# A change to a kernel

A Trainium2 kernel in Tile. Each change is traced through the code before it is run; then its result is given, and at the end why.

## The inputs

From the reference program:

~~~python
D_MODEL = 1024
BATCH = 1
SEQ = 512
DEPTH = 2
GRID_W = 64
CTX_LEN = 256
N_EVEN = (DEPTH + 1) // 2
N_ODD = DEPTH // 2
EPS = 1e-6
CHUNK = 128
D_A = D_MODEL
A_GROUPS = 8
A_GROUP_DIM = D_A // A_GROUPS
D_B = D_MODEL
HYENA_ORDER = 2
SHORT_CONV = 3
FILTER_EMB = 33
FILTER_BANDS = (FILTER_EMB - 1) // 2
FILTER_HIDDEN = 64
DECAY_TARGET = 1e-2
FAST_DECAY_PCT = 0.3
SLOW_DECAY_PCT = 1.5
MIN_DECAY = math.log(DECAY_TARGET) / SLOW_DECAY_PCT
MAX_DECAY = math.log(DECAY_TARGET) / FAST_DECAY_PCT
D_IN_EVEN = 2 * D_A + (HYENA_ORDER + 1) * D_B
HEAD_DIM = 128
N_HEADS = D_MODEL // HEAD_DIM
N_KV_HEADS = 2
GQA_GROUP = N_HEADS // N_KV_HEADS
Q_BLOCK = 128
ROPE_THETA = 10000.0
D_QKV = (N_HEADS + 2 * N_KV_HEADS) * HEAD_DIM
D_FF = ((8 * D_MODEL + 3 * 256 - 1) // (3 * 256)) * 256
kernel_name = 'hybrid_gmlp_hyena_gqa_prefix_dit'
_first_inputs = setup_inputs
_narrow_inputs = setup_inputs
~~~

The reference program's inputs, by name, type and shape:

~~~text
x: float32 [1, 512, 1024]
c: float32 [1, 1024]
ctx: float32 [1, 256, 1024]
c_ctx: float32 [1024]
mod_w: float32 [2, 1024, 6144]
mod_b: float32 [2, 6144]
norm1_g: float32 [2, 1024]
norm2_g: float32 [2, 1024]
ffn_w_gu: float32 [2, 1024, 5632]
ffn_w_down: float32 [2, 2816, 1024]
even_w_in: float32 [1, 1024, 5120]
gmlp_ln_g: float32 [1, 1024]
gmlp_ln_b: float32 [1, 1024]
gmlp_w_s: float32 [1, 8, 128, 128]
gmlp_b_s: float32 [1, 8, 128]
hyena_conv_w: float32 [1, 3, 3072]
hyena_conv_b: float32 [1, 3072]
hyena_f_w1: float32 [1, 33, 64]
hyena_f_b1: float32 [1, 64]
hyena_f_w2: float32 [1, 64, 64]
hyena_f_b2: float32 [1, 64]
hyena_f_w3: float32 [1, 64, 4096]
hyena_freq: float32 [1, 2, 64]
hyena_skip: float32 [1, 2, 1024]
even_w_out: float32 [1, 2048, 1024]
attn_w_qkv: float32 [1, 1024, 1536]
attn_q_g: float32 [1, 128]
attn_k_g: float32 [1, 128]
attn_w_o: float32 [1, 1024, 1024]
final_g: float32 [1024]
~~~

## The kernel

This version passes the check below. Parts that the changes do not touch are left out, as marked.

~~~python
import math
from contextlib import ExitStack, contextmanager
import numpy as np
import concourse.bass as bass
import concourse.tile as tile
from concourse import mybir
F32 = mybir.dt.float32
F32R = mybir.dt.float32r
AF = mybir.ActivationFunctionType
ALU = mybir.AluOpType
AX = mybir.AxisListType
P = 128
D = 1024
KT = D // P
NL, NC_ = 512, 256
T = NL + NC_
HP = 2000
NPS = (2, 4)
HF = 2000
NACT = 2
NE = 1
NFI = 2
TT = T // P
DFF = 2816
MAGIC = 12582912.0
EPS = 1e-6
LINE = 128
EDGE = 96
def _rne12(x):
    m, e = np.frexp(np.asarray(x, np.float64))
    return np.ldexp(np.rint(m * 4096.0) / 4096.0, e).astype(np.float32)
def _split(x):
    hi = _rne12(x)
    return hi, _rne12(x - hi.astype(np.float64))
def _perm(n):
    return np.concatenate([np.arange(0, n, 2), np.arange(1, n, 2)])
def _blk(a):
    r, c = a.shape
    return a.reshape(r // P, P, c).transpose(1, 0, 2)
def make_consts():
# ... lines 41 to 54 left out
    for n in (NL, NC_):
# ... lines 56 to 58 left out
        for mat in (np.cos(a), -np.sin(a)):
            for part in _split(_blk(mat).reshape(P, -1)):
                fl.append(part)
    out["k_filt"] = np.concatenate(fl, axis=1)
    f32 = np.float32
    zs, ts = [], []
    for n in (NL, NC_):
# ... lines 66 to 69 left out
        z = np.concatenate([t, np.cos(ang), -np.sin(ang)], axis=-1).astype(f32)
        zs.append(z[_perm(n)])
        ts.append(t[_perm(n)])
    z = np.concatenate(zs, 0).T
    out["k_z"] = np.zeros((97, T // 2), f32)
# ... lines 75 to 81 left out
    col = np.tile(np.arange(64), rows).astype(f32)
# ... lines 83 to 88 left out
class Builder:
    def __init__(self, tc, A, out, dbg=None):
        self.tc, self.nc, self.A, self.out, self.dbg = tc, tc.nc, A, out, dbg or {}
        self.n = 0
        self.filler, self.nfill, self.mp = iter(()), 1, None
        self.lined = set()
    def t(self, pool, shape, dt, tag, bufs=None):
        self.n += 1
        shape = list(shape)
        name = f"{tag}_{self.n}"
        if pool in self.lined:
            row = 4 * math.prod(shape[2:])
            n = shape[1]
            while n * row % LINE:
                n += 1
            if n != shape[1]:
                return pool.tile([shape[0], n, *shape[2:]], dt, tag=tag, name=name, bufs=bufs)[:, 0:shape[1]]
        return pool.tile(shape, dt, tag=tag, name=name, bufs=bufs)
    def dump(self, name, ap, view=lambda d: d):
        if name in self.dbg:
            self.nc.sync.dma_start(view(self.dbg[name]), ap)
    def behind(self, late, early):
        self.tc.add_manual_dep(late.ins, early.ins.name, mybir.DependencyInfo(mybir.DependencyClass.NoSync, mybir.DependencyReason.DATA), reason="behind")
    def mm3(self, outs, lh, ll, rhs, start, stop):
        mm = self.nc.tensor.matmul
        for o, (rh, _) in zip(outs, rhs):
            mm(o, lh, rh, start=start, stop=False)
        for o, (_, rl) in zip(outs, rhs):
            mm(o, lh, rl, start=False, stop=False)
        for o, (rh, _) in zip(outs, rhs):
            mm(o, ll, rh, start=False, stop=stop)
    def split(self, pool, src, shape, tag, hi_eng=None, bufs=None):
        hi = self.t(pool, shape, F32R, tag + "h", bufs)
        lo = self.t(pool, shape, F32R, tag + "l", bufs)
        (hi_eng or self.nc.scalar.copy)(hi, src)
        self.nc.vector.tensor_sub(lo, src, hi.bitcast(F32))
        return hi, lo
    def wload(self, src):
        a, b = src.shape[1:]
        self.fill(self.nfill)
        raw = self.t(self.wp, [P, a, b], F32, "raw", self.wbufs[0])
        self.nc.sync.dma_start(raw, src)
        hi = self.t(self.wp, [P, a, b], F32R, "whi", self.wbufs[1])
        lo = self.t(self.wp, [P, a, b], F32R, "wlo", self.wbufs[2])
        self.nc.scalar.copy(hi, raw)
        self.nc.vector.tensor_sub(lo, raw, hi.bitcast(F32))
        return hi, lo
    def wcols(self, w, c0, n):
        per = 1024 // n
        res = []
        for k in range(0, KT, per):
            src = w[k * P:(k + per) * P, c0:c0 + n].rearrange("(a p) b -> p a b", p=P)
            hi, lo = self.wload(src)
            res += [(hi[:, i, :], lo[:, i, :]) for i in range(per)]
        return res
    def psA(self):
        return self.t(self.pp, [P, 512], F32, "pp")
    def psN(self):
        return self.psB()
    def psB(self):
        return self.t(self.pc, [P, 512], F32, "pc")
    @contextmanager
    def weights(self, raw, hi, lo, side=None):
        with self.pool(f"wp{self.n}", side) as self.wp:
            self.wbufs = (raw, hi, lo)
            yield
    @contextmanager
    def psum(self):
        mk = lambda n, b: self.tc.tile_pool(name=n, bufs=b, space=bass.MemoryType.PSUM, reuse_waits="tile")
        with mk("pp", 4) as self.pp, mk("pc", 3) as self.pc, mk("pa", 1) as self.pa:
            yield
    @contextmanager
    def pool(self, name, side=None):
        with self.tc.tile_pool(name=name, bufs=1, side=side, reuse_waits="tile") as p:
            self.lined.add(p)
            yield p
    def build(self, upto=99):
        nc, tc = self.nc, self.tc
        with ExitStack() as es:
            self.base = es.enter_context(self.pool("base"))
            edge = es.enter_context(self.pool("edge", "right"))
            edge.tile([P, EDGE // 4], F32, tag="edge", name="edge", bufs=1)
            self.dr = es.enter_context(tc.tile_pool(name="dr", bufs=1, space=bass.MemoryType.DRAM))
# ... lines 172 to 224 left out
    def consts(self):
        nc, A = self.nc, self.A
        b = self.base
        self.eye = self.t(b, [P, P], F32, "eye")
        nc.sync.dma_start(self.eye, A["k_eye"])
# ... lines 230 to 242 left out
        self.negh = self.few[:, 0:8]
        nc.vector.memset(self.negh, -0.5)
        self.modT = [self.t(b, [P, 48, 2], F32, f"modT{l}") for l in range(2)]
        self.moddr = [self.t(self.dr, [2, 6 * D], F32, f"moddr{l}") for l in range(2)]
        self.first = self.adaln(0, 0)
    def prologue(self):
        nc, A = self.nc, self.A
        b = self.base
        pr = self.t(b, [P, P], F32, "pr")
        row = 0
        for name, n in (("norm1_g", 16), ("norm2_g", 16), ("hyena_conv_w", 72), ("hyena_conv_b", 24)):
            src = A[name]
            src = src.rearrange("o k f -> (o k f)") if len(src.shape) == 3 else src.rearrange("o f -> (o f)")
            nc.sync.dma_start(pr[row:row + n, :], src.rearrange("(a p) -> a p", p=P))
            row += n
        pt = self.psB()
        nc.tensor.transpose(pt[:, 0:P], pr, self.eye)
        self.pcol = self.t(b, [P, P], F32, "pcol")
        nc.vector.tensor_copy(self.pcol, pt[:, 0:P])
        self.AB = {}
    def adaln_steps(self, groups):
        for l, g in groups:
            yield from self.adaln(l, g)
    def fill(self, n=1):
        for _ in range(n):
            next(self.filler, None)
    def adaln(self, l, g):
        nc, A = self.nc, self.A
        ps = self.t(self.pa, [P, 512], F32, "pa")
        src = A["mod_w"][l, :, g * 2048:(g + 1) * 2048].rearrange("k (j f) -> k j f", f=512)
        for hlf in range(2):
            hs = slice(hlf * 256, (hlf + 1) * 256)
            for k in range(KT):
                raw = self.t(self.mp, [P, 4, 256], F32, "mod", 1) if self.mp else self.t(self.wp, [P, 4, 256], F32, "raw", self.wbufs[0])
                nc.sync.dma_start(raw, src[k * P:(k + 1) * P, :, hs])
                for j in range(4):
                    nc.tensor.matmul(ps[32 * j:32 * j + 32, hs], self.sc[:, k, :], raw[:, j, :],
                                     start=k == 0, stop=k == KT - 1, tile_position=(0, 32 * j))
                yield
        br = self.t(self.base, [P, 512], F32, "modb", 1)
        nc.gpsimd.memset(br, 0.0)
        src = A["mod_b"][l, g * 2048:(g + 1) * 2048].rearrange("(j f) -> j f", f=512)
        mr = self.t(self.base, [P, 512], F32, "modr", 1)
        for cnd in range(2):
            nc.sync.dma_start(br[cnd:P:32, :], src)
        nc.vector.tensor_add(mr, ps, br)
        pt = self.t(self.pa, [P, 512], F32, "pa")
        for i in range(4):
            nc.tensor.transpose(pt[:, i * P:(i + 1) * P], mr[:, i * P:(i + 1) * P], self.eye)
        dst = self.modT[l][:, g * 16:(g + 1) * 16, :].rearrange("p (j b) c -> p b j c", b=4)
        nc.vector.tensor_copy(dst, pt.rearrange("p (b j c) -> p b j c", b=4, c=32)[:, :, :, 0:2])
        for cnd in range(2):
            nc.sync.dma_start(self.moddr[l][cnd, g * 2048:(g + 1) * 2048].rearrange("(j f) -> j f", f=512), mr[cnd:P:32, :])
    def modcols(self, l, which):
        nc = self.nc
        m = self.modT[l]
        sh, sc = (0, 8) if which == 1 else (24, 32)
        a = self.t(self.base, [P, KT, 2], F32, f"A{l}{which}")
        gcol = self.pcol[:, (which - 1) * 16 + l * 8:(which - 1) * 16 + l * 8 + 8]
        nc.vector.scalar_tensor_tensor(a, m[:, sc:sc + 8, :], 1.0, gcol.unsqueeze(2).to_broadcast([P, KT, 2]), op0=ALU.add, op1=ALU.mult)
        return a, m[:, sh:sh + 8, :]
    def rstd(self, ss, n, eps):
        nc = self.nc
        nc.vector.tensor_scalar(ss, ss, 1.0 / n, eps, op0=ALU.mult, op1=ALU.add)
        return nc.gpsimd.tensor_tensor(ss, ss, self.negh[:, 0:ss.shape[1]], op=ALU.pow)
    def norm_hT(self, xs, l, which, hp, tag, yp, order=None):
        nc = self.nc
        n, sp = len(xs), self.sp
        big = [self.t(hp, [P, KT, n * P], F32R, tag + i) for i in "hl"]
        a, bb = self.modcols(l, which)
        for q in order or range(len(xs)):
            with self.tc.high_priority(offset=0):
                cnd, x = q // 4, xs[q]
                ss = self.t(sp, [P, 1], F32, "nss", 4)
                y = self.t(yp, [P, D], F32, "nxn", 2)
                junk = big[1][:, :, q * P:(q + 1) * P]
                nc.scalar.activation(junk, x.rearrange("p (f t) -> p f t", t=P), AF.Square, accum_out=ss)
                self.rstd(ss, D, EPS)
                nc.vector.tensor_scalar(y, x, ss, None, op0=ALU.mult)
                for f0 in (0, 4):
                    ps = self.psA() if l * 2 + which in NPS else self.psB()
                    h = self.t(sp, [P, 512], F32, "nh", 3).rearrange("p (a b) -> p a b", b=P)
                    for i in range(4):
                        nc.tensor.transpose(ps[:, i * P:(i + 1) * P], y[:, (f0 + i) * P:(f0 + i + 1) * P], self.eye)
                    for i in range(4):
                        o, s, sa, sb = h[:, i, :], ps[:, i * P:(i + 1) * P], a[:, f0 + i, cnd:cnd + 1], bb[:, f0 + i, cnd:cnd + 1]
                        if i < NACT:
                            nc.scalar.activation(o, s, AF.Identity, scale=sa, bias=sb)
                        else:
                            nc.vector.tensor_scalar(o, s, sa, sb, op0=ALU.mult, op1=ALU.add)
                    hi, lo = (t[:, f0:f0 + 4, q * P:(q + 1) * P] for t in big)
                    nc.scalar.copy(hi, h)
                    nc.vector.tensor_sub(lo, h, hi.bitcast(F32))
                    for i in range(4):
                        self.dump(f"{tag}{l}{which}", h[:, i, :], lambda d: d[(f0 + i) * P:(f0 + i + 1) * P, q * P:(q + 1) * P])
        return [tuple(t[:, f, :] for t in big) for f in range(KT)]
    def norm_in(self, xp, toks):
        nc, A = self.nc, self.A
        junk = self.big[0][0].rearrange("p a t -> p (a t)")[:, 0:D]
        for i in toks:
            x = self.t(xp, [P, D], F32, "x0", 3)
            src = A["x"][0, i * P:(i + 1) * P, :] if i < 4 else A["ctx"][0, (i - 4) * P:(i - 3) * P, :]
            nc.sync.dma_start(x, src)
            ss = self.few[:, 9 + i:10 + i]
            nc.scalar.activation(junk, x, AF.Square, accum_out=ss)
            self.rstd(ss, D, EPS)
            nc.vector.tensor_scalar(x, x, ss, None, op0=ALU.mult)
            for f0, eng in ((0, nc.scalar.copy), (4, nc.vector.tensor_copy)):
                ps = self.psA()
                for j in range(4):
                    nc.tensor.transpose(ps[:, j * P:(j + 1) * P], x[:, (f0 + j) * P:(f0 + j + 1) * P], self.eye)
                for j in range(0, 4, 2):
                    eng(self.xT[(f0 + j) // 2][:, :, i * P:(i + 1) * P], ps[:, j * P:(j + 2) * P].rearrange("p (a b) -> p a b", b=P))
    def norm_in_mod(self, fs):
        nc = self.nc
        if not fs.start:
            self.hT = []
            self.ab0 = self.modcols(0, 1)
        a, bb = self.ab0
        hs = []
        for f in range(fs.start, fs.stop):
            xT = self.xT[f // 2][:, f % 2, :]
            h = self.t(self.wp, [P, T], F32, "whi", self.wbufs[1])
            for c, sl in ((0, slice(0, NL)), (1, slice(NL, T))):
                if c == 0:
                    nc.vector.tensor_scalar(h[:, sl], xT[:, sl], a[:, f, c:c + 1], bb[:, f, c:c + 1], op0=ALU.mult, op1=ALU.add)
                else:
                    nc.scalar.activation(h[:, sl], xT[:, sl], AF.Identity, scale=a[:, f, c:c + 1], bias=bb[:, f, c:c + 1])
            hs.append(h)
        if fs.start:
            self.big.append([self.t(self.hp0, [P, 2, T], F32R, "hT", 8) for _ in "hl"])
        for f, h in zip(range(fs.start, fs.stop), hs):
            hi, lo = (x[:, f % 2, :] for x in self.big[f // 2])
            nc.scalar.copy(hi, h)
            nc.vector.tensor_sub(lo, h, hi.bitcast(F32))
            self.hT.append((hi, lo))
            self.dump("hT01", h, lambda d: d[f * P:(f + 1) * P, :])
    def sin_layer(self, sp, ps, bcol, fcol, outs):
        nc = self.nc
        w = T // 2
        u = self.t(sp, [P, w], F32, "su")
        k = self.t(sp, [P, w], F32, "sk")
        nc.vector.tensor_scalar(u, ps[:, 0:w], bcol, fcol, op0=ALU.add, op1=ALU.mult)
        nc.vector.tensor_scalar(k, u, 1.0 / (2 * math.pi), MAGIC, op0=ALU.mult, op1=ALU.add)
        nc.vector.tensor_scalar(k, k, MAGIC, None, op0=ALU.subtract)
        c1 = 6.28125
        c2 = float(np.float32(2 * math.pi - c1))
        for c in (c1, c2):
            nc.vector.scalar_tensor_tensor(u, k, -c, u, op0=ALU.mult, op1=ALU.add)
        lim = float(np.nextafter(np.float32(math.pi), np.float32(0)))
        nc.vector.tensor_scalar(u, u, lim, -lim, op0=ALU.min, op1=ALU.max)
        if len(outs) == 1:
            nc.scalar.activation(outs[0], u, AF.Sin)
        else:
            for i, out in enumerate(outs):
                nc.scalar.activation(out, u[i * 64:(i + 1) * 64, :], AF.Sin)
    def filter_hidden(self, fp):
# ... lines 400 to 417 left out
        with self.pool("filt0", "right") as f0:
# ... lines 419 to 440 left out
            H = self.t(f0, [P, T], F32, "fH")
# ... lines 442 to 472 left out
    def filter_taps(self, fp, o, cc, He, ones):
        nc, A = self.nc, self.A
        C = 256
# ... lines 476 to 489 left out
        for mt in (1, 2, 3, 0, 5, 4):
# ... lines 491 to 495 left out
            hf = self.t(fp, [P, 2, C], F32, "hf", 3)
            nc.vector.tensor_tensor(hf, ps.rearrange("p (e c) -> p e c", e=2), dec.unsqueeze(1).to_broadcast([P, 2, C]), op=ALU.mult)
            ab = self.t(fp, [P, C], F32, "ab", 3)
            ah = self.t(fp, [P, 2, C], F32, "ah", 1)
# ... lines 500 to 524 left out
        rn = self.rn[:, o * 8 + cc * 2:o * 8 + cc * 2 + 2, :]
        nc.vector.tensor_scalar(rn[:, :, 0:1], rr[:, :, 0:1], 1.0 / NL, None, op0=ALU.mult)
        nc.vector.tensor_scalar(rn[:, :, 1:2], rr[:, :, 1:2], 1.0 / NC_, None, op0=ALU.mult)
        return o, cc, hsp, snh, snl
    def filter_dft(self, fp, o, cc, hsp, snh, snl):
# ... lines 530 to 560 left out
    def project_fm(self, w, f):
        lat, cx = self.psA(), self.psA()
        for k in range(KT):
            wh, wl = w[k]
            h, l = self.hT[k]
            fs = slice(f * P, (f + 1) * P)
            self.mm3([lat, cx[:, 0:NC_]], wh[:, fs], wl[:, fs], [(h[:, 0:NL], l[:, 0:NL]), (h[:, NL:T], l[:, NL:T])], k == 0, k == KT - 1)
        return lat, cx
    def short_conv(self, pool, lat, cx, ft):
        nc = self.nc
        y = self.t(pool, [P, T], F32, "page", 6)
        tap = lambda k: self.pcol[:, 32 + k * 24 + ft:33 + k * 24 + ft]
        for ps, o, n in ((lat, 0, NL), (cx, NL, NC_)):
            nc.scalar.activation(y[:, o:o + n], ps[:, 0:n], AF.Identity, scale=tap(1), bias=self.pcol[:, 104 + ft:105 + ft])
            nc.vector.scalar_tensor_tensor(y[:, o + 1:o + n], ps[:, 0:n - 1], tap(0), y[:, o + 1:o + n], op0=ALU.mult, op1=ALU.add)
            nc.vector.scalar_tensor_tensor(y[:, o:o + n - 1], ps[:, 1:n], tap(2), y[:, o:o + n - 1], op0=ALU.mult, op1=ALU.add)
        return y
    @staticmethod
    def halves(page, seg):
        o, n = (0, NL) if seg == 0 else (NL, NC_)
        h = n // 2
        pos = page[:, o + h:o + n].rearrange("p (j two) -> p two j", two=2)
        rev = page[:, o:o + h].rearrange("p (j two) -> p two j", two=2)[:, ::-1, ::-1]
        return pos, rev
    def project_pages(self, pg, c2):
        pages = [[None] * 3 for _ in range(2)]
        for part in range(3):
            w = self.wcols(self.A["even_w_in"][0], 2048 + part * D + c2 * 256, 256)
            for i in range(2):
                pages[i][part] = self.short_conv(pg, *self.project_fm(w, i), part * 8 + c2 * 2 + i)
                self.dump("hb", pages[i][part], lambda d: d[part, c2 * 2 + i])
        return pages
    def load_dft(self, pool):
        kd = self.t(pool, [P, 6400], F32R, "kd")
        self.nc.gpsimd.dma_start(kd, self.A["k_dft"])
        lat = [kd[:, i * 512:(i + 1) * 512].rearrange("p (t k) -> p t k", t=2) for i in range(10)]
        cx = [kd[:, 5120 + i * 128:5120 + (i + 1) * 128].rearrange("p (t k) -> p t k", t=1) for i in range(10)]
        self.dft = [[(m[i], m[5 + i]) for i in range(5)] for m in (lat, cx)]
    def hyena(self, cp, pg, hp):
        for c2 in range(4):
            pages = self.project_pages(pg[c2 % 2], c2)
            if c2 == 3:
                big = [[self.t(hp, [P, 2, T], F32R, "hT", 8) for _ in "hl"] for _ in range(4)]
                ysu = [self.load_y([x[:, f % 2, :] for x in big[f // 2]], f) for f in range(8)]
            for i in range(2):
                with self.tc.high_priority(offset=HP):
                    self.long_convs(cp, c2 * 2 + i, *pages[i])
        return ysu
    def load_y(self, dst, f):
        nc = self.nc
        self.fill()
        raw = self.t(self.wp, [P, 1024], F32, "raw", self.wbufs[0])[:, 0:T]
        nc.sync.dma_start(raw, self.yu[f] if f < 8 else self.yz[f - 8])
        hi, lo = dst
        nc.scalar.copy(hi, raw)
        nc.vector.tensor_sub(lo, raw, hi.bitcast(F32))
        return hi, lo
    def long_convs(self, cp, ct, vb, x1, x2):
        nc = self.nc
        for o, gate in ((0, x1), (1, x2)):
# ... lines 621 to 636 left out
            xs = []
            for seg, (o_, n) in enumerate(((0, 4), (512, 2))):
                pt = self.psB()
                for b in range(n):
                    nc.tensor.transpose(pt[:, b * P:(b + 1) * P], sd[:, o_ + b * P:o_ + (b + 1) * P], self.eye)
                xs.append(self.split(cp, pt[:, 0:n * P], [P, n * P], f"X{seg}", bufs=1))
            npm = []
            for seg in range(2):
                nt = 2 if seg == 0 else 1
                h = nt * P
                K = self.dft[seg]
# ... lines 648 to 694 left out
                else:
                    if seg == 0:
                        z = self.t(cp, [P, T], F32, "zf")
                    dp, dm = self.halves(z, seg)
                nc.vector.scalar_tensor_tensor(dp, two(da), rn, gp, op0=ALU.mult, op1=ALU.mult)
                nc.vector.scalar_tensor_tensor(dm, two(sa), rn, gm, op0=ALU.mult, op1=ALU.mult)
                npm.append((dp, dm))
            pm = npm
        self.dump("z", z, lambda d: d[ct])
        nc.sync.dma_start(self.yz[ct], z)
    def project_tm(self, lhs, w, c0, toks, wk, tail=0):
        banks = [self.psA() if i < 4 else self.psB() for i in range(len(toks))]
        blocks = list(range(0, wk, 2))
        last = blocks[len(blocks) - tail:]
        def prod(ps, q, k, hi, lo):
            for a in range(2):
                h, l = lhs[k + a]
                ts = slice(q * P, (q + 1) * P)
                for i, (x, y) in enumerate(((h, hi), (l, hi), (h, lo))):
                    self.nc.tensor.matmul(ps, x[:, ts], y[:, a, :], start=k + a == 0 and i == 0, stop=k + a == wk - 1 and i == 2)
        load = lambda k: self.wload(w[k * P:(k + 2) * P, c0:c0 + 512].rearrange("(a p) b -> p a b", p=P))
        for k in blocks[:len(blocks) - tail]:
            hi, lo = load(k)
            for ps, q in zip(banks, toks):
                prod(ps, q, k, hi, lo)
        ws = [load(k) for k in last]
        for ps, q in zip(banks, toks):
            for k, (hi, lo) in zip(last, ws):
                prod(ps, q, k, hi, lo)
        return banks
    def gmlp(self, gp):
        nc, A = self.nc, self.A
# ... lines 727 to 741 left out
        for name, src in (("lng", A["gmlp_ln_g"][0]), ("lnb", A["gmlp_ln_b"][0]), ("bs", A["gmlp_b_s"][0].rearrange("g p -> (g p)"))):
            r = self.t(gp, [P, D], F32, name)
            nc.sync.dma_start(r, src.partition_broadcast(P))
            rows.append(r)
        v = [self.t(gp, [P, D], F32, "gv", TT) for _ in range(TT)]
        for cg in range(2):
            banks = self.project_tm(self.hT, A["even_w_in"][0], D + cg * 512, range(TT), KT, 0)
            for i, ps in enumerate(banks):
                nc.scalar.activation(v[i][:, cg * 512:(cg + 1) * 512], ps, AF.Gelu)
        with self.tc.high_priority(offset=HP):
            for i in range(TT):
# ... lines 753 to 764 left out
    def spatial_gate(self, gp, i, v, sv, ws, rows):
# ... lines 766 to 772 left out
        nc.vector.bn_aggr(mv, st)
        self.rstd(mv[:, 1:2], 1.0, 1e-5)
        nc.vector.tensor_scalar(v, v, mv[:, 0:1], mv[:, 1:2], op0=ALU.subtract, op1=ALU.mult)
        nc.vector.tensor_mul(v, v, lg)
        nc.vector.tensor_add(v, v, lb)
# ... lines 778 to 787 left out
    def gate_rows(self, pool, l, idx, n):
        res = []
        for c in range(n):
            g = self.t(pool, [P, D], F32, f"gate{c}", 1)
            self.nc.sync.dma_start(g, self.moddr[l][c, idx * D:(idx + 1) * D].partition_broadcast(P))
            res.append(g)
        return res
    def gated_add(self, pool, x, ps, gate, cg, eng=None):
        nc = self.nc
        cs = slice(cg * 512, (cg + 1) * 512)
        tmp = self.t(self.sp, [P, 512], F32, "nh", 3)
        return nc.vector.tensor_mul(tmp, ps, gate[:, cs]), (eng or nc.gpsimd).tensor_add(x[:, cs], x[:, cs], tmp)
    def mix_out(self, mp, yp, pg, xs, ys):
        nc, A = self.nc, self.A
# ... lines 802 to 804 left out
        class Lazy:
            def __getitem__(_, k):
                while k >= len(ys):
                    ys.append(self.load_y([place.pop(0) for _ in "hl"], len(ys)))
                return ys[k]
        gates = self.gate_rows(mp, 0, 2, 2)
        lazy = Lazy()
        for cg in range(2):
            banks = self.project_tm(lazy, A["even_w_out"][0], cg * 512, range(TT), 16, 2 * cg)
            if cg == 0:
                for i in range(TT):
                    src = A["x"][0, i * P:(i + 1) * P, :] if i < 4 else A["ctx"][0, (i - 4) * P:(i - 3) * P, :]
                    nc.sync.dma_start(xs[i], src)
            self.adds = [self.gated_add(mp, xs[i], ps, gates[i // 4], cg) for i, ps in enumerate(banks)]
        for i in range(TT):
            self.dump("xm0", xs[i], lambda d: d[i])
    def norm_pairs(self, xs, l, pairs, hp, tp):
        nc = self.nc
        big = [self.t(hp, [P, 7, 4, len(pairs) * P], F32R, "B" + i) for i in "hl"]
        a, bb = self.modcols(l, 2)
        sums = [self.t(tp, [P, 4, P], F32, "tt", 3) for _ in range(3)]
        for j, pair in enumerate(pairs):
            with self.tc.high_priority(offset=0):
                hs = []
                for q in pair:
                    cnd, x = q // 4, xs[q]
                    ss = self.t(self.sp, [P, 1], F32, "nss", 4)
                    h = self.t(tp, [P, KT, P], F32, "nh8", 2)
                    y = self.t(tp, [P, D], F32, "nxn", 2)
                    nc.scalar.activation(y, x, AF.Square, accum_out=ss)
                    w = self.rstd(ss, D, EPS)
                    v = nc.vector.tensor_scalar(y, x, ss, None, op0=ALU.mult)
                    if q + 2 < len(self.adds):
                        self.behind(self.adds[q + 2][0], v)
                        self.behind(self.adds[q + 2][1], w)
                    for f0 in (0, 4):
                        ps = self.psA()
                        for i in range(4):
                            nc.tensor.transpose(ps[:, i * P:(i + 1) * P], y[:, (f0 + i) * P:(f0 + i + 1) * P], self.eye)
                        for i in range(4):
# ... lines 845 to 847 left out
                            else:
                                nc.vector.tensor_scalar(o, s, sa, sb, op0=ALU.mult, op1=ALU.add)
                    hs.append(h)
                h1, h2 = hs
                qs = slice(j * P, (j + 1) * P)
                hi, lo = (t[:, :, :, qs] for t in big)
                top, bot = (lambda h: h[:, 0:4, :]), (lambda h: h[:, 4:8, :])
                def put(d, src):
                    nc.scalar.copy(hi[:, d], src)
                    nc.vector.tensor_sub(lo[:, d], src, hi[:, d].bitcast(F32))
# ... lines 858 to 867 left out
                self.normed = nc.vector.tensor_sub(bot(h1), bot(h1), t2)
                put(6, bot(h1))
        return [tuple(t[:, i] for t in big) for i in range(7)]
    def weight_pairs(self, sp, fp, w, ca, cb, eng):
        nc = self.nc
        raws = []
        for c0 in (ca, cb):
            raw = self.t(self.wp, [P, KT, P], F32, "raw", self.wbufs[0])
            nc.sync.dma_start(raw, w[:, c0:c0 + P].rearrange("(a p) b -> p a b", p=P))
            raws.append(raw)
        ra, rb = raws
        a11, a12, a21, a22 = ra[:, 0:4, :], ra[:, 4:8, :], rb[:, 0:4, :], rb[:, 4:8, :]
        def split(src, pool, tag, bufs):
            hi, lo = (self.t(pool, src.shape, F32R, tag + i, bufs) for i in ("hi", "lo"))
            nc.scalar.copy(hi, src)
            nc.vector.tensor_sub(lo, src, hi.bitcast(F32))
            return hi, lo
        st = self.t(sp, [P, KT, P], F32, "st", 1)
        s1, s2 = st[:, 0:4, :], st[:, 4:8, :]
        first = eng.tensor_add(s1, a21, a22)
        if eng is nc.vector:
            self.behind(first, self.normed)
        eng.tensor_sub(s2, s1, a11)
        h0, l0 = split(ra, self.wp, "w", self.wbufs[1])
        h3, l3 = split(a22, fp, "v", 2)
        eng.tensor_sub(a11, a11, a21)
        eng.tensor_sub(a12, a12, s2)
        h1, l1 = split(st, self.wp, "w", self.wbufs[1])
        h2, l2 = split(ra, sp, "s", 2)
        two = lambda h, l: [(h[:, 0:4, :], l[:, 0:4, :]), (h[:, 4:8, :], l[:, 4:8, :])]
        return two(h0, l0) + two(h1, l1) + two(h2, l2) + [(h3, l3)]
    def ffn_blocks(self, xs, l):
        nc, A = self.nc, self.A
        ntt = len(xs)
        n = ntt * P // 2
        nff = DFF // P
        pairs = [(0, 1), (2, 3), (4, 5)][:ntt // 2]
        order = [p[0] for p in pairs] + [p[1] for p in pairs]
        wgu, wd = A["ffn_w_gu"][l], A["ffn_w_down"][l]
        acts = [self.t(self.dr, [P, 2 * n], F32, f"act{l}_{f}") for f in range(nff)]
        early = 1
        with self.pool(f"ffe{l}") as ep:
            with self.pool(f"ffs{l}") as sp:
                with self.pool("Bs", "right") as bp:
                    with self.pool(f"ffn{l}n") as tp:
                        b = self.norm_pairs(xs, l, pairs, bp, tp)
                    with self.pool(f"ffa{l}") as fp:
                        self.gate_up(fp, sp, b, wgu, acts, n)
            with self.pool("fact", "right") as rp, self.pool(f"ffb{l}") as fp:
                gates = self.gate_rows(fp, l, 5, 2 if ntt == 6 else 1)
                kept = 12 if ntt == 6 else nff
                for i in "hl":
                    self.t(rp, [P, 2 * n], F32R, "fo" + i, 3)
                def load(k):
                    pool, tag, bufs = (ep, "fe", early) if k < early else (rp, "fk", kept - early) if k < kept else (rp, "fo", 3)
                    raw = self.t(self.wp, [P, 1024], F32, "raw", self.wbufs[0])[:, 0:2 * n]
                    nc.sync.dma_start(raw, acts[k])
                    return self.split(pool, raw, [P, 2 * n], tag, bufs=bufs)
                class Lazy:
                    have = {}
                    def __getitem__(_, k):
                        if k not in _.have:
                            _.have[k] = load(k)
                        return _.have[k]
                lazy = Lazy()
                lazy.have = {}
                for cg in range(2):
                    for k in range(kept, nff):
                        lazy.have.pop(k, None)
                    banks = self.project_tm(lazy, wd, cg * 512, range(ntt), nff, 2 * cg)
                    for i, ps in enumerate(banks):
                        q = order[i]
                        with self.tc.high_priority(offset=0):
                            self.gated_add(fp, xs[q], ps, gates[q // 4], cg)
                for q in range(ntt):
                    self.dump(f"xf{l}", xs[q], lambda d: d[q])
    def gate_up(self, fp, sp, b, wgu, acts, n):
        nc = self.nc
        b11, b21, b22, t1, t2, t3, t4 = b
        mm = nc.tensor.matmul
        def prod(ps, wt, bt, first, last):
            (wh, wl), (bh, bl) = wt, bt
            for k in range(4):
                for i, (x, y) in enumerate(((wh, bh), (wl, bh), (wh, bl))):
                    mm(ps, x[:, k, :], y[:, k, :], start=first and k == 0 and i == 0, stop=last and k == 3 and i == 2, skip_group_check=not first)
        self.mp = fp
        weights = lambda f: self.weight_pairs(sp, fp, wgu, f * P, DFF + f * P, nc.gpsimd if f else nc.vector)
        nxt, store = weights(0), []
        for f in range(len(acts)):
            a11, a12, s1, s2, s3, s4, a22 = nxt
            X, Y = (self.psB()[:, 0:n] for _ in range(2))
            Z, W = (self.psA()[:, 0:n] for _ in range(2))
            a0 = self.t(fp, [P, n], F32, "fa", 2)
            a1 = self.t(fp, [P, n], F32, "p1", 2)
            p5 = self.t(fp, [P, n], F32, "p5", 2)
            prod(X, a11, b11, True, True)
            nc.scalar.copy(a1, X)
            prod(X, a12, b21, False, True)
            nc.scalar.activation(a0, X, AF.Silu)
            if f + 1 < len(acts):
                nxt = weights(f + 1)
            self.fill()
            prod(W, s1, t1, True, True)
            nc.scalar.copy(p5, W)
            prod(Y, s2, t2, True, True)
            nc.vector.tensor_add(a1, Y, a1)
            prod(Z, s3, t3, True, True)
            nc.vector.tensor_add(Z, Z, a1)
            nc.vector.tensor_add(p5, Z, p5)
            for d, x in store:
                nc.sync.dma_start(d, x)
            self.fill()
            prod(W, s4, b22, False, True)
            nc.vector.tensor_add(a1, W, a1)
            nc.scalar.activation(a1, a1, AF.Silu)
            prod(Z, a22, t4, False, True)
            nc.vector.tensor_mul(a0, a0, Z)
            nc.vector.tensor_mul(a1, a1, p5)
            store = [(acts[f][:, i * n:(i + 1) * n], x) for i, x in enumerate((a0, a1))]
        self.fill(99)
        self.mp = None
        for d, x in store:
            nc.sync.dma_start(d, x)
    def ffn(self, hp, xs, l):
        nc, A = self.nc, self.A
        ntt = len(xs)
        w = ntt * P
        with self.pool("fny") as yp:
            hT = self.norm_hT(xs, l, 2, hp, "hT", yp)
        with self.pool(f"ffn{l}") as fp:
            fin = self.final_gain(fp) if l else None
            ys = [self.t(fp, [P, D], F32, "fy", ntt) for _ in range(ntt)]
            wgu, wd = A["ffn_w_gu"][l], A["ffn_w_down"][l]
            ng = DFF // 256
            for gi in range(ng):
                if gi == 1:
                    gates = self.gate_rows(fp, l, 5, 2 if ntt == 6 else 1)
                if gi == ng - 1:
                    for q in range(ntt):
                        nc.vector.tensor_mul(ys[q], ys[q], gates[q // 4])
                        nc.vector.tensor_add(xs[q], xs[q], ys[q])
                nt = (384, 384) if ntt == 6 else (256, 256) if gi == 0 else (512,)
                acts = []
                for i in range(2):
                    a = self.t(fp, [P, w], F32, "fa", 2)
                    for part in range(2):
                        wt = self.wcols(wgu, part * DFF + (gi * 2 + i) * P, P)
                        bk = [self.psA() for _ in nt]
                        sl = [slice(sum(nt[:j]), sum(nt[:j + 1])) for j in range(len(nt))]
                        for k in range(KT):
                            h, lo = hT[k]
                            self.mm3([b[:, 0:n] for b, n in zip(bk, nt)], *wt[k], [(h[:, x], lo[:, x]) for x in sl], k == 0, k == KT - 1)
                        o = 0
                        for b, n in zip(bk, nt):
# ... lines 1022 to 1025 left out
                            o += n
                    acts.append(self.split(fp, a, [P, w], "fas", bufs=3))
                dn = [self.wload(wd[(gi * 2 + i) * P:(gi * 2 + i + 1) * P, :].rearrange("(a p) b -> p a b", a=1)) for i in range(2)]
                for q in range(ntt):
                    ts = slice(q * P, (q + 1) * P)
                    for cg in range(2):
                        cs = slice(cg * 512, (cg + 1) * 512)
                        ps = self.psB()
                        for i in range(2):
                            wh, wl = dn[i]
                            ah, al = acts[i]
                            for j, (x, y) in enumerate(((ah, wh), (al, wh), (ah, wl))):
                                nc.tensor.matmul(ps, x[:, ts], y[:, 0, cs], start=i == 0 and j == 0, stop=i == 1 and j == 2)
                        if gi == 0:
# ... lines 1040 to 1042 left out
                        else:
                            with self.tc.high_priority(offset=0):
                                self.gated_add(fp, xs[q], ps, gates[q // 4], cg, nc.vector if l and (q == 3 or cg) else None)
                            if l:
                                self.final(xs[q], ys[q], fin, q, cg)
                    if gi == ng - 1:
                        self.dump(f"xf{l}", xs[q], lambda d: d[q])
    def qk_norm_rope(self, ap, ps, nh, tabs, g):
# ... lines 1051 to 1055 left out
        self.nqss += 1
        ss = self.few[:, c0:c0 + nh]
        sq = self.t(ap, [P, P], F32, "qsq", 2)
        for h in range(nh):
            nc.scalar.activation(sq, x[:, h * P:(h + 1) * P], AF.Square, accum_out=ss[:, h:h + 1])
        self.rstd(ss, P, EPS)
        x3 = x.rearrange("p (h d) -> p h d", d=P)
        bc = lambda a: a.unsqueeze(1).to_broadcast([P, nh, P])
# ... lines 1064 to 1067 left out
        else:
# ... lines 1069 to 1072 left out
            b64 = lambda a: a.unsqueeze(1).to_broadcast([P, nh, 64])
            nc.vector.tensor_mul(y3, x3, bc(ta))
            nc.gpsimd.tensor_mul(t4[:, :, 0, :], x4[:, :, 1, :], b64(tb[:, 0:64]))
            nc.gpsimd.tensor_mul(t4[:, :, 1, :], x4[:, :, 0, :], b64(tb[:, 64:128]))
            nc.vector.tensor_add(y, y, t)
        nc.vector.tensor_mul(y3, y3, ss.unsqueeze(2).to_broadcast([P, nh, P]))
        return y
    def transpose_split(self, ps, src, n, hi, lo):
        for j in range(n):
            js = slice(j * P, (j + 1) * P)
            self.nc.tensor.transpose(ps[:, js], src[:, js], self.eye)
        v = ps[:, 0:n * P].rearrange("p (b q) -> p b q", b=n)
        self.nc.scalar.copy(hi, v)
        self.nc.vector.tensor_sub(lo, v, hi.bitcast(F32))
    def attention_in(self, hp, kvp, xs):
        nc, A = self.nc, self.A
        with self.pool("an", "right") as yp:
            self.hT = self.norm_hT(xs, 1, 1, hp, "hT", yp, [0, 2, 4, 1, 3, 5])
        qT = [[[self.t(kvp, [P, 4, P], F32R, f"qT{p}", 8) for p in "hl"] for _ in range(4)] for _ in range(2)]
        kT = [self.t(kvp, [P, 2, T], F32R, f"kT{p}") for p in "hl"]
        V = [[self.t(kvp, [P, 256], F32R, f"V{p}", TT) for p in "hl"] for _ in range(TT)]
        with self.pool("attq", "right") as ap:
            rp = self.t(ap, [P, 2, 4, 64], F32, "rope")
            nc.sync.dma_start(rp.rearrange("p s q d -> p (s q d)"), A["k_rope"])
            tabs = []
            for name in ("attn_q_g", "attn_k_g"):
                g = self.t(ap, [P, P], F32, "qkg", 2)
                nc.sync.dma_start(g, A[name][0].partition_broadcast(P))
                ta = self.t(ap, [P, 4, P], F32, f"ta{name}")
                tb = self.t(ap, [P, 4, P], F32, f"tb{name}")
                bc = lambda a: a.unsqueeze(1).to_broadcast([P, 4, 64])
                g1, g2 = bc(g[:, 0:64]), bc(g[:, 64:128])
                nc.vector.tensor_mul(ta[:, :, 0:64], rp[:, 0], g1)
                nc.vector.tensor_mul(ta[:, :, 64:128], rp[:, 0], g2)
                nc.vector.scalar_tensor_tensor(tb[:, :, 0:64], rp[:, 1], -1.0, g2, op0=ALU.mult, op1=ALU.mult)
                nc.vector.tensor_mul(tb[:, :, 64:128], rp[:, 1], g1)
                tabs.append((ta, tb, g))
            w = A["attn_w_qkv"][0]
            banks = self.project_tm(self.hT, w, 1024, range(TT), KT, 0)
            for q, ps in enumerate(banks):
                kq = (q + 2) % 6
                k = self.qk_norm_rope(ap, ps, 2, (tabs[1][0][:, q], tabs[1][1][:, q]) if q < 4 else None, tabs[1][2])
                sl = slice(kq * P, (kq + 1) * P)
                self.transpose_split(self.psB(), k, 2, kT[0][:, :, sl], kT[1][:, :, sl])
                nc.scalar.copy(V[kq][0], ps[:, 256:512])
                nc.vector.tensor_sub(V[kq][1], ps[:, 256:512], V[kq][0].bitcast(F32))
            for cg in range(2):
                banks = self.project_tm(self.hT, w, cg * 512, range(4), KT, 2 * cg)
                for q, ps in enumerate(banks):
                    y = self.qk_norm_rope(ap, ps, 4, (tabs[0][0][:, q], tabs[0][1][:, q]), None)
                    self.transpose_split(self.psB(), y, 4, *qT[cg][q])
        return qT, kT, V
    def attention(self, ap, xs, qT, kT, V):
        nc, A, tc = self.nc, self.A, self.tc
        oT = []
        gates = self.gate_rows(ap, 1, 2, 1)
        ones = self.t(ap, [P, P], F32, "ones")
        nc.vector.memset(ones, 1.0)
        with ExitStack() as es:
            mk = lambda n, b: es.enter_context(tc.tile_pool(name=n, bufs=b, space=bass.MemoryType.PSUM, reuse_waits="tile"))
            pools = mk("att2", 2), mk("att1", 3), mk("attv", 1)
            hp = es.enter_context(self.pool("heads", "right"))
            for h in range(8):
                g = h // 4
                q = [[t[:, h % 4, :] for t in qT[g][qt]] for qt in range(4)]
                v = [[t[:, g * P:(g + 1) * P] for t in vv] for vv in V]
                oT.append(self.head(ap, hp, *pools, q, [t[:, g, :] for t in kT], v, P ** -0.5, ones))
        with self.psum():
            for cg in range(2):
                banks = self.project_tm(oT, A["attn_w_o"][0], cg * 512, range(4), KT, 2 * cg)
                for i, ps in enumerate(banks):
                    self.gated_add(ap, xs[i], ps, gates[0], cg)
            for i in range(4):
                self.dump("xm1", xs[i], lambda d: d[i])
    def head(self, op, ap, p2, p1, pv, q, k, V, scale, ones):
        nc = self.nc
        oh, ol = (self.t(op, [P, NL], F32R, f"oT{i}", 8) for i in "hl")
        ps = self.t(pv, [P, 512], F32, "pv")
        for hf in range(2):
            PT = [self.t(ap, [P, TT, 256], F32R, f"PT{i}", 2) for i in "hl"]
            dg = self.t(ap, [P, 2, P], F32, "dg", 2)
            for i in range(2):
                s = self.t(p2, [P, 2, 512], F32, "sc")
                self.mm3([s[:, j, 0:384] for j in range(2)], *q[hf * 2 + i], [(k[0][:, j * 384:(j + 1) * 384], k[1][:, j * 384:(j + 1) * 384]) for j in range(2)], True, True)
                sv = s[:, :, 0:384]
                m = self.t(ap, [P, 1], F32, "m", 4)
                nc.vector.tensor_reduce(m, sv, axis=AX.XY, op=ALU.max)
                nc.vector.tensor_scalar(m, m, -scale, None, op0=ALU.mult)
                r = self.t(ap, [P, 1], F32, "r", 4)
                e = self.t(ap, [P, T], F32, "e", 2)
                nc.scalar.activation(e.rearrange("p (i k) -> p i k", i=2), sv, AF.Exp, bias=m, scale=scale, accum_out=r)
                nc.vector.reciprocal(r, r)
                nc.scalar.activation(dg[:, i, :], self.eye, AF.Copy, scale=r)
                qs = slice(i * P, (i + 1) * P)
                for b0, nb in ((0, 4), (4, 2)):
                    self.transpose_split(self.t(p1, [P, 512], F32, "pt"), e[:, b0 * P:(b0 + nb) * P], nb, PT[0][:, b0:b0 + nb, qs], PT[1][:, b0:b0 + nb, qs])
            hs = slice(hf * 256, (hf + 1) * 256)
            rb = self.t(p1, [P, 512], F32, "pt")
            nc.tensor.matmul(rb[:, 0:256], ones, dg.rearrange("p a b -> p (a b)"), start=True, stop=True)
            rs = self.t(self.sp, [P, 512], F32, "nh", 3)[:, 0:256]
            nc.scalar.copy(rs, rb[:, 0:256])
            for j in range(TT):
                self.mm3([ps[:, hs]], V[j][0], V[j][1], [(PT[0][:, j, :], PT[1][:, j, :])], j == 0, j == TT - 1)
            o = self.t(ap, [P, 256], F32, "o", 2)
            nc.vector.tensor_mul(o, ps[:, hs], rs)
            nc.scalar.copy(oh[:, hs], o)
            nc.vector.tensor_sub(ol[:, hs], o, oh[:, hs].bitcast(F32))
        return oh, ol
    def final_gain(self, fp):
        g = self.t(fp, [P, D], F32, "fing")
        self.nc.sync.dma_start(g, self.A["final_g"].partition_broadcast(P))
        return g
    def final(self, x, y, g, i, cg):
        nc = self.nc
        halves = [slice(0, 512), slice(512, D)]
        if cg == 0:
            self.fss = self.t(self.sp, [P, 2], F32, "fss", 4)
        ss = self.fss
        nc.scalar.activation(y[:, halves[cg]], x[:, halves[cg]], AF.Square, accum_out=ss[:, cg:cg + 1])
        if cg == 0:
            return
        r = self.t(self.sp, [P, 1], F32, "nss", 4)
        nc.vector.tensor_add(r, ss[:, 0:1], ss[:, 1:2])
        self.rstd(r, D, EPS)
        for h in halves:
            if i < NE:
                nc.scalar.activation(y[:, h], x[:, h], AF.Copy, scale=r)
                nc.gpsimd.tensor_mul(y[:, h], y[:, h], g[:, h])
            else:
                nc.vector.scalar_tensor_tensor(y[:, h], x[:, h], r, g[:, h], op0=ALU.mult, op1=ALU.mult)
            nc.sync.dma_start(self.out[i * P:(i + 1) * P, h], y[:, h])
_INS = ["x", "c", "ctx", "c_ctx", "mod_w", "mod_b", "norm1_g", "norm2_g", "ffn_w_gu", "ffn_w_down", "even_w_in", "gmlp_ln_g", "gmlp_ln_b", "gmlp_w_s", "gmlp_b_s", "hyena_conv_w", "hyena_conv_b", "hyena_f_w1", "hyena_f_b1", "hyena_f_w2", "hyena_f_b2", "hyena_f_w3", "hyena_freq", "hyena_skip", "even_w_out", "attn_w_qkv", "attn_q_g", "attn_k_g", "attn_w_o", "final_g"]
def kernel(**inputs):
    import concourse.bacc as bacc
    from concourse.bass_utils import run_bass_kernel_spmd
    nc = bacc.Bacc("TRN2", target_bir_lowering=False, num_devices=1)
    arrays, aps = {}, {}
    src = {k: np.ascontiguousarray(inputs[k]) for k in _INS}
    src.update(make_consts())
    for name, a in src.items():
        arrays[f"in_{name}"] = a
        aps[name] = nc.dram_tensor(f"in_{name}", a.shape, mybir.dt.from_np(a.dtype), kind="ExternalInput").ap()
    out = nc.dram_tensor("out_0", (NL, D), F32, kind="ExternalOutput").ap()
# ... lines 1216 to 1220 left out
~~~

## The check

Each version is built for the chip and then run in the instruction-level simulator with its race detector on. The run must end, and the outputs must be finite and agree with the reference within bounds. A version can fail by a data race, a semaphore race, a deadlock, NaN or inf, wrong values, a read of memory that it has not written, or a refusal by the build. The simulator fills memory that was never written with NaN and refuses most reads of bytes that still belong to an earlier tile. Tile gives a tile its slot at its first write; tiles of one tag take their slots in the order in which the code first writes them, while other ready work may be reordered; a deadlock over slots is found when the kernel is built. The race detector takes semaphore waits and drains, with what follows from them, as order. Queue order serves between TensorE's matmuls and transposes, except in the row-tile case below; on another engine it does not order a compute instruction's write after an earlier compute instruction's read, whatever the distance. It also counts as data races, when nothing orders them, two engines on one PSUM bank and 32-partition quadrant, reads included; two matmuls from different row tiles of one tiling mode into one bank and quadrant; and two Pool instructions in which different Q7 cores both read or both write the same 16 partitions, the cores being counted from each operand's start partition. A wait on an engine's compute instruction covers its earlier compute instructions. Most reads of SBUF or PSUM bytes last written under another tensor's name are refused, padding included.

## Change 1, to the kernel above

~~~diff
--- before.py
+++ after.py
@@ -310,15 +310,19 @@
         n, sp = len(xs), self.sp
         big = [self.t(hp, [P, KT, n * P], F32R, tag + i) for i in "hl"]
         a, bb = self.modcols(l, which)
-        for q in order or range(len(xs)):
+        for at, q in enumerate(order or range(len(xs))):
             with self.tc.high_priority(offset=0):
                 cnd, x = q // 4, xs[q]
                 ss = self.t(sp, [P, 1], F32, "nss", 4)
                 y = self.t(yp, [P, D], F32, "nxn", 2)
                 junk = big[1][:, :, q * P:(q + 1) * P]
                 nc.scalar.activation(junk, x.rearrange("p (f t) -> p f t", t=P), AF.Square, accum_out=ss)
-                self.rstd(ss, D, EPS)
-                nc.vector.tensor_scalar(y, x, ss, None, op0=ALU.mult)
+                w = self.rstd(ss, D, EPS)
+                v = nc.vector.tensor_scalar(y, x, ss, None, op0=ALU.mult)
+                if at + 2 < len(self.adds):
+                    self.behind(self.adds[at + 2][0], v)
+                    if self.adds[at + 2][1].ins.engine == w.ins.engine:
+                        self.behind(self.adds[at + 2][1], w)
                 for f0 in (0, 4):
                     ps = self.psA() if l * 2 + which in NPS else self.psB()
                     h = self.t(sp, [P, 512], F32, "nh", 3).rearrange("p (a b) -> p a b", b=P)
@@ -935,10 +939,11 @@
                     for k in range(kept, nff):
                         lazy.have.pop(k, None)
                     banks = self.project_tm(lazy, wd, cg * 512, range(ntt), nff, 2 * cg)
+                    self.adds = []
                     for i, ps in enumerate(banks):
                         q = order[i]
                         with self.tc.high_priority(offset=0):
-                            self.gated_add(fp, xs[q], ps, gates[q // 4], cg)
+                            self.adds.append(self.gated_add(fp, xs[q], ps, gates[q // 4], cg))
                 for q in range(ntt):
                     self.dump(f"xf{l}", xs[q], lambda d: d[q])
     def gate_up(self, fp, sp, b, wgu, acts, n):
@@ -1140,8 +1145,7 @@
         with self.psum():
             for cg in range(2):
                 banks = self.project_tm(oT, A["attn_w_o"][0], cg * 512, range(4), KT, 2 * cg)
-                for i, ps in enumerate(banks):
-                    self.gated_add(ap, xs[i], ps, gates[0], cg)
+                self.adds = [self.gated_add(ap, xs[i], ps, gates[0], cg) for i, ps in enumerate(banks)]
             for i in range(4):
                 self.dump("xm1", xs[i], lambda d: d[i])
     def head(self, op, ap, p2, p1, pv, q, k, V, scale, ones):
~~~

### Trace

1. Hunks, in diff order.
 - Hunk 1a, `norm_hT`: `at` now numbers the trips of `order or range(len(xs))`. Tags, shapes and indices of the tiles stay as they were.
 - Hunk 1b, same loop: `w` and `v` keep the Pool pow and the Vector multiply of a trip. NoSync edges make `self.adds[at + 2][0]` follow `v`, and `self.adds[at + 2][1]` follow `w` when the engines match. Tiles involved are `nss` (4 slots), `nxn` (2), `nh` (3), and PSUM `pc` (3) or `pp` (4).
 - Hunk 2, `ffn_blocks`: `self.adds` is reset for each `cg` and collects one pair of instructions per bank.
 - Hunk 3, `attention`: the list replaces the bare loop, so `self.adds` has four pairs there. Operands are the same.

2. Direction of the edges. `behind(late, early)` calls `add_manual_dep(late.ins, early.ins.name, ...)`, so the gated multiply, which stands earlier in the code, has to be scheduled after the later-written `v`. Such a backward edge is satisfiable only while `v` needs nothing that the late add, or something behind it, supplies. `norm_pairs` already makes edges of this form, with different tiles; step 7 compares them.

3. Which adds reach which norm? `ffn_blocks` builds `order = [p[0] for p in pairs] + [p[1] for p in pairs]`, which for six tiles is 0,2,4,1,3,5. `attention_in` calls `norm_hT(xs, 1, 1, hp, "hT", yp, [0, 2, 4, 1, 3, 5])`, the same sequence. The call order in `build` is left out. The layer arguments and the matching sequences show layer 0's blocks feeding layer 1's attention. At entry `self.adds` has six pairs, from `cg` = 1. The direct data question: does `v(at)` read an `xs` tile that `adds[at+2]` writes? `v(0)` reads xs[0], written by `adds[0]`; `v(1)` reads xs[2], from `adds[1]`; `v(3)` reads xs[1], from `adds[3]`. The index stays two behind, so plain data makes no cycle.

4. Engine legality of the edges: `adds[..][0]` and `v` are both Vector. `adds[..][1]` is Pool through `(eng or nc.gpsimd)`, and `rstd` returns a Pool instruction. The new test admits only equal engines. A NoSync edge within one in-order queue is therefore meaningful, and no operand changes.

5. Do slots make a cycle in `attention_in`? PSUM first. `project_tm` takes `self.psA() if i < 4 else self.psB()`, so banks[4] and banks[5] are `pc` tiles. In the norm, `l * 2 + which` is 3, which is not in `NPS = (2, 4)`; hence `ps = self.psB()`, tag `pc` with three slots.
 - Trip at=0: `v(0)` writes y0 in the first `nxn` slot and `adds[2]` may follow. Transposes of y0 need two `pc` tiles, one per `f0`.
 - Trip at=1: `v(1)` writes y1 in the second `nxn` slot, then `adds[3]` may follow. Two further `pc` tiles are needed.
 - Trip at=2: `v(2)` writes y2, which needs the slot of y0 or of y1; here y0's comes free first, since its transposes stand first in the code order of `pc`. That slot frees only after all eight transposes of y0. `adds[4][0]` stands behind `v(2)`.
 - Trip at=3: `v(3)` needs y1's slot, and `adds[5][0]` stands behind `v(3)`.

 With banks[4] and banks[5] still held, one `pc` slot is left. y0's transposes for `f0` = 0 take it; those for `f0` = 4 need another. banks[4] frees by its only reader, `adds[4][0]`; banks[5] by `adds[5][0]`. Both are now behind `v(2)` and `v(3)`.

6. Can the first transpose tile be evacuated and give its slot back? Its readers write `h = self.t(sp, [P, 512], F32, "nh", 3)`, with `sp` being `self.sp`. `gated_add` writes `tmp = self.t(self.sp, [P, 512], F32, "nh", 3)`: the same tag. Tiles of one tag are first written in code order, so the h of trip 0 cannot be first written before the tmp of `adds[4]` and of `adds[5]`. Those tmps are written by `adds[4][0]` and `adds[5][0]` themselves. So the chain closes:
 `adds[4][0]` waits for `v(2)`; `v(2)` waits for y0's slot; y0's slot waits for the `f0` = 4 transposes; these wait for a `pc` slot; each `pc` slot waits for `adds[4][0]`, `adds[5][0]`, or an h that comes after both in `nh`.
 The cycle does not rest on luck of scheduling, since no link is a priority.

 Suppose the PSUM pool were entered anew in unseen lines, leaving three free `pc` slots at the start. y0 then uses two and y1 needs two, four altogether. None is evacuated, because h still waits for the tmp of `adds[5]`. y1's last transposes get no slot, `v(3)` gets no `nxn` slot, and `adds[5][0]` never goes. The cycle remains.

7. Contrast with `norm_pairs`, which has the same edges. There the PSUM is `ps = self.psA()`, whose slots banks 0 to 3 give back through `adds[0]` to `adds[3]`. The evacuation goes to `h = self.t(tp, [P, KT, P], F32, "nh8", 2)`, a tag that no gated add uses. The transposes of trips 0 and 1 can thus be read out with `adds[4]` and `adds[5]` pending. Neither feature holds in `norm_hT` at this call, so the difference is real.

8. Hunk 3 with the final-layer `ffn`: four adds, so edges exist for at = 0 and 1 only. `v(0)` and `v(1)` use the two `nxn` slots without waiting for a transpose. `l * 2 + which` is 4, in `NPS`, so `pp` is used, and its slots come back through `adds[0]`, `adds[1]`. `adds[2]` and `adds[3]` follow with no need of an h. No cycle is seen within these tags. Whether the `fny` tiles fall on bytes of `gates` rests on placement in left-out lines.

9. Races and values: the arithmetic is untouched and the data dependences stay with Tile, so nothing there points to a race or a wrong result. SBUF does not grow.

10. Weighing: the slot cycle in layer 1's attention norm is met at build time, ahead of any simulation, and holds on every schedule allowed by code-order first writes. Forecast: the build finds a deadlock, with `adds[4][0]`/`adds[5][0]`, the `nxn` slots, the `pc` banks and the shared `nh` tag in the loop.

Verdict before the run: it deadlocks (chance of passing: 6 in 100).

### Result

The version deadlocked.

~~~text
DeadlockException: Deadlock detected!
Tile raw_2519_13679 (needed by I-13680, InstDMACopy from kernel.py::130) is waiting for a slot of tag 'raw' of pool 'wp0' (bufs=3); all of that tag's slots are held by raw_2478_13455, raw_2513_13619, raw_2516_13649.
Tile whi_2479_13457 (needed by I-13459, InstTensorCopy from kernel.py::133) is waiting for a slot of tag 'whi' of pool 'wp0' (bufs=3); all of that tag's slots are held by whi_2470_13331, whi_2473_13373, whi_2476_13415.
Tile pc_2394_13109 (needed by I-13111, InstMatmult from kernel.py::330) is waiting for a slot of tag 'pc' of pool 'pc' (bufs=3); all of that tag's slots are held by pc_2316_12533, pc_2317_12534, pc_2392_13097.
Tile nxn_2403_13152 (needed by I-13156, InstTensorScalarPtr from kernel.py::321) is waiting for a slot of tag 'nxn' of pool 'an' (bufs=2); all of that tag's slots are held by nxn_2391_13092, nxn_2397_13122.
If the tiles on a line above must be live at the same time, raise bufs= for their tag or give some of them another tag.
  line 1220, in kernel: with tile.TileContext(nc, schedule_with_timeline_sim=True) as tc:
~~~

## Trying a fix

Steps 5 and 6 found this loop. In the message, pc_2316 and pc_2317 are banks[4] and banks[5], and pc_2392 is y0's first transpose tile; pc_2394 is its second. nxn_2403 is y2, waiting for y0 or y1, nxn_2391 and nxn_2397. A repair must take h out of the gated adds' `nh` order.

~~~diff
--- before.py
+++ after.py
@@ -326,5 +326,5 @@
                 for f0 in (0, 4):
                     ps = self.psA() if l * 2 + which in NPS else self.psB()
-                    h = self.t(sp, [P, 512], F32, "nh", 3).rearrange("p (a b) -> p a b", b=P)
+                    h = self.t(yp, [P, 512], F32, "nh", 3).rearrange("p (a b) -> p a b", b=P)
                     for i in range(4):
                         nc.tensor.transpose(ps[:, i * P:(i + 1) * P], y[:, (f0 + i) * P:(f0 + i + 1) * P], self.eye)
~~~

With h in `yp`, y0 is evacuated through the one free `pc` slot, y2 gets its `nxn` slot, `adds[4]` frees a bank, and y1, `v(3)` and `adds[5]` follow. Every edge stays. The pools `an` and `fny` grow from 8 to 14 KiB per partition; `attq` and `ffn1` after them are likely larger, so space should hold. The chief risk is the hidden final norm, where `fny` or hT bytes may lie on `gates`. Chance of passing: 77 in 100.

The patched version passed the check.

The run confirms that moving `h` to `yp` breaks the loop, and with it the `nh` link; the patched version was not run on a chip. The patch cures the fault, keeps all the change's edges and gives up only space, 6 KiB per partition in each norm pool. The forecast's sizes of `attq` and its fear about `gates` leaned on left-out lines. The try's sentence that a repair must take h out of the `nh` order is too strict. By the same count, transposing through `psA` at this call would give y0 and y1 the four `pp` slots that `adds[0]` to `adds[3]` free, so `v(2)` and `v(3)` could go with h still waiting; that repair was not run.

## Why change 1 failed

The rule comes from the account of Tile under "The check": tiles of one tag are first written in code order, so an instruction put behind a later-written one must not hold a place or a slot which that one needs. Before the change `norm_hT` had no such edges, so the gated adds could run, write their `tmp` tiles and free their banks before the norm needed either.

On a chip. The build stops while the instructions are being ordered, so no program exists and nothing reaches a chip.

The trace in hindsight. The forecast was right. Steps 5 and 6 decided it, and they hold. The message prints the `pc` and `nxn` states but not the `nh` link; the patched version bears that link out, since it moves only `h` out of the shared tag.

Step 3 rested on a left-out call order, and the held slots bear it out. Step 6's case of a PSUM pool entered anew was not run, though its count of four tiles for three slots holds. Step 7 leans on left-out evacuation lines in `norm_pairs`. Step 8's finding of no cycle in the last layer agrees with the patched version, which keeps those edges and passes, though with `h` in `yp`.

To carry over. When an added edge makes an earlier-written instruction wait for a later one, list every slot the later one needs (here `nxn`, `pc`, `nh`) and check that none is freed only through the delayed instruction, including through a tag both share in code order.
